# A change to a kernel

A Trainium2 kernel in raw Bass. Each change is traced through the code before it is run; then its result is given, and at the end why.

## The inputs

From the reference program:

~~~python
D_MODEL = 1024
BATCH = 1
SEQ = 256
DEPTH = 1
DEC_BATCH = 1
DEC_SEQ = 256
PAST_LEN = 128
PLE_DIM = 256
EPS = 1e-6
CONV_K = 4
SSD_HEADS = 16
SSD_HEAD_DIM = 64
SSD_INNER = SSD_HEADS * SSD_HEAD_DIM
SSD_GROUPS = 4
SSD_STATE = 128
SSD_XBC = SSD_INNER + 2 * SSD_GROUPS * SSD_STATE
SSD_CHUNK = 128
GDN_HEADS = 8
GDN_HEAD_DIM = 128
GDN_INNER = GDN_HEADS * GDN_HEAD_DIM
GDN_CHUNK = 64
PEER_HEADS = 8
PEER_KEYS = 128
PEER_EXPERTS = PEER_KEYS * PEER_KEYS
PEER_QDIM = 256
PEER_TOPK = 16
PEER_BLOCK = 128
IN_SIZES = (SSD_INNER, SSD_XBC, 2 * SSD_HEADS, 3 * GDN_INNER, GDN_INNER, 2 * GDN_HEADS, 2 * GDN_HEADS, D_MODEL, D_MODEL)
IN_COLS = sum(IN_SIZES)
IN_SPLITS = tuple(int(s) for s in np.cumsum(IN_SIZES)[:-1])
kernel_name = 'hybrid_bissd_bigdn_peer_encoder'
~~~

The reference program's inputs, by name, type and shape:

~~~text
x_prompt: float32 [1, 256, 1024]
x_sample: float32 [1, 256, 1024]
p_prompt: float32 [1, 1, 256, 256]
p_sample: float32 [1, 1, 256, 256]
norm_mix: float32 [1, 1024]
w_in: float32 [1, 1024, 9280]
ssd_conv_w: float32 [1, 4, 2048]
ssd_conv_b: float32 [1, 2048]
ssd_a_log: float32 [1, 2, 16]
ssd_dt_bias: float32 [1, 2, 16]
ssd_d: float32 [1, 16]
ssd_norm: float32 [1, 1024]
w_ssd_out: float32 [1, 1024, 1024]
gdn_conv_w: float32 [1, 4, 3072]
gdn_a_log: float32 [1, 2, 8]
gdn_dt_bias: float32 [1, 2, 8]
gdn_norm: float32 [1, 128]
w_gdn_out: float32 [1, 1024, 1024]
w_out: float32 [1, 1024, 1024]
norm_ffn: float32 [1, 1024]
peer_query: float32 [1, 1024, 2048]
peer_keys: float32 [1, 8, 2, 128, 128]
expert_u: float32 [1, 16384, 1024]
expert_v: float32 [1, 16384, 1024]
norm_ple: float32 [1, 1024]
w_ple_gate: float32 [1, 1024, 1024]
w_ple_proj: float32 [1, 256, 1024]
norm_final: float32 [1024]
~~~

## The kernel

This version passes the check below. Parts that the changes do not touch are left out, as marked.

~~~python
import collections
import numpy as np
import concourse.bass as bass
from concourse import mybir
from concourse.alu_op_type import AluOpType as ALU
ACT = mybir.ActivationFunctionType
AX = mybir.AxisListType
F32 = mybir.dt.float32
F32R = mybir.dt.float32r
U32 = mybir.dt.uint32
P = 128
SEQS = 2
L = 256
T = SEQS * L
TT = T // P
TS = L // P
D = 1024
KT = D // P
PLE = 256
EPS = 1e-6
# ... lines 21 to 23 left out
PEER_H, PEER_K, TOPK = 8, 128, 16
NHZ = 2 * PEER_H
HK = PEER_H * TOPK
CW = 512
N_CONV = (SSD_H * SSD_P + 2 * SSD_G * SSD_N + 3 * GDN_H * GDN_D) // P
NEG = -3.0e38
DENSE = 3
# ... lines 31 to 45 left out
def squares():
    p, c = np.arange(P)[:, None], np.arange(P)[None, :]
    m = {"eye": p == c, "ones": p == p + 0 * c, "le": p <= c, "ge": p >= c, "lt": p < c, "gt": p > c, "iota": c + 0 * p}
    for b in (1, 2, 4, 8, 16, 32, 64):
        m[f"lvl{b}"] = (p // (2 * b) == c // (2 * b)) & (p // b != c // b)
    return np.concatenate([np.broadcast_to(m[k], (P, P)).astype(np.float32) for k in SQUARES], axis=1)
# ... lines 52 to 64 left out
    def done(self, ins):
        self.k += 1
        ins.then_inc(self.sem, 1)
        self.eng.wait_ge(self.sem, self.value())
# ... lines 69 to 74 left out
    def take(self, name, shape, dt=F32):
        size = 4 * int(np.prod(shape[1:]))
        size += -size % 32
        assert self.at + size <= self.end, (name, self.at + size - self.end)
        t = self.nc.alloc_sbuf_tensor_at(f"{name}_sb", shape, dt, offset=self.at)
        self.at += size
        return t
# ... lines 82 to 93 left out
def build(nc, ins, outs):
# ... lines 95 to 105 left out
    m.sq = r.take("squares", [P, len(SQUARES), P])
# ... lines 107 to 110 left out
    m.h = r.take("h", [P, TT, D])
    m.h_region = lambda: Region(nc, h_at, h_at + 16 * KB)
    rows_at = r.at
    m.nh = r.take("n_high", [P, KT, T], F32R)
    m.nl = r.take("n_low", [P, KT, T], F32R)
    m.rows = nc.alloc_sbuf_tensor_at("expert_rows_sb", [P, ROW_SLOTS, D], F32, offset=rows_at)
    m.stat = r.take("stat", [P, 3, TT])
    m.eps = r.take("eps", [P, 1])
    m.ps = nc.alloc_psum_tensor("ps", [P, 8, CW], F32)
    m.gate_pre = nc.dram_tensor("gate_pre", (SIDE, P, T), F32, kind="Internal").ap()
    m.gain_row = nc.dram_tensor("ple_gain_row", (1, D), F32, kind="Internal").ap()
# ... lines 122 to 125 left out
def products(pe, out, stationary, moving, ready=lambda k: None):
    n = len(stationary)
    for k, ((ah, al), (bh, bl)) in enumerate(zip(stationary, moving)):
        ready(k)
        pe.matmul(out, ah, bh, start=k == 0, stop=False)
        pe.matmul(out, ah, bl, start=False, stop=False)
        last = pe.matmul(out, al, bh, start=False, stop=k == n - 1)
    return last
# ... lines 134 to 142 left out
class NormT:
    def __init__(self, nc, m, region, tag, col):
        self.nc, self.m, self.col = nc, m, col
        self.xs = region.take(f"{tag}_scaled", [P, TT, D])
# ... lines 147 to 149 left out
    def act(self, act, ready=lambda tt: None, between=lambda: None):
        m = self.m
        for tt in range(TT):
            ready(tt)
            act.activation(self.xs[:, tt, :], m.h[:, tt, :], ACT.Square,
                           accum_out=m.stat[:, 0, tt:tt + 1]).then_inc(self.sq_done, 1)
        act.wait_ge(self.ms_done, 1)
        act.activation(m.stat[:, 2, :], m.stat[:, 1, :], ACT.Sqrt).then_inc(self.root_done, 1)
        between()
        for kt in range(KT):
            act.wait_ge(self.turned, kt + 1)
            act.activation(m.nh[:, kt, :], m.ps[:, kt, :], ACT.Copy,
                           scale=m.colp[:, self.col + kt:self.col + kt + 1]).then_inc(self.high_done, 1)
    def dve(self, dve):
        m, st = self.m, Steps(dve, self.vec)
        dve.wait_ge(self.sq_done, TT)
        dve.tensor_scalar(m.stat[:, 1, :], m.stat[:, 0, :], 1.0 / D, EPS, ALU.mult, ALU.add).then_inc(self.ms_done, 1)
        dve.wait_ge(self.root_done, 1)
        st.done(dve.reciprocal(m.stat[:, 0, :], m.stat[:, 2, :]))
# ... lines 169 to 171 left out
        for kt in range(KT):
            dve.wait_ge(self.high_done, kt + 1)
            dve.scalar_tensor_tensor(m.nl[:, kt, :], m.ps[:, kt, :], m.colp[:, self.col + kt:self.col + kt + 1],
                                     bits32(m.nh[:, kt, :]), ALU.mult, ALU.subtract).then_inc(self.out_done, 1)
# ... lines 176 to 183 left out
class NormTiles(NormT):
    def act(self, act, ready=lambda tt: None, between=lambda: None):
        m = self.m
        def squares(tt):
            ready(tt)
            act.activation(self.xs[:, tt, :], m.h[:, tt, :], ACT.Square,
                           accum_out=m.stat[:, 0, tt:tt + 1]).then_inc(self.sq_done, 1)
        def root(tt):
            act.wait_ge(self.ms_done, tt + 1)
            act.activation(m.stat[:, 2, tt:tt + 1], m.stat[:, 1, tt:tt + 1], ACT.Sqrt).then_inc(self.root_done, 1)
        squares(0)
        for tt in range(1, TT):
            squares(tt)
# ... lines 197 to 199 left out
        for kt in range(KT):
            act.wait_ge(self.turned, kt + 1)
            act.activation(m.nh[:, kt, :], m.ps[:, kt, :], ACT.Copy,
                           scale=m.colp[:, self.col + kt:self.col + kt + 1]).then_inc(self.high_done, 1)
    def dve(self, dve, ready=lambda: None):
        m, st = self.m, Steps(dve, self.vec)
        def mean(tt):
            dve.wait_ge(self.sq_done, tt + 1)
            dve.tensor_scalar(m.stat[:, 1, tt:tt + 1], m.stat[:, 0, tt:tt + 1], 1.0 / D, EPS, ALU.mult, ALU.add).then_inc(self.ms_done, 1)
        def scale(tt):
            dve.wait_ge(self.root_done, tt + 1)
            st.done(dve.reciprocal(m.stat[:, 0, tt:tt + 1], m.stat[:, 2, tt:tt + 1]))
# ... lines 212 to 219 left out
        for kt in range(KT):
            dve.wait_ge(self.high_done, kt + 1)
            dve.scalar_tensor_tensor(m.nl[:, kt, :], m.ps[:, kt, :], m.colp[:, self.col + kt:self.col + kt + 1],
                                     bits32(m.nh[:, kt, :]), ALU.mult, ALU.subtract).then_inc(self.out_done, 1)
def mixer_stages(nc, m):
    m.xt = m.region(AT_XT, AT_OG).take("ssd_tokens", [P, TT, D])
    m.og = m.region(AT_OG, AT_CH).take("gdn_tokens", [P, TT, D])
# ... lines 227 to 238 left out
def project_stage(nc, m):
# ... lines 240 to 277 left out
    squared, summed, rooted, inverted, spread, scaled = (
# ... lines 279 to 311 left out
    with nc.Block() as block:
        @block.sync
        def _(sp):
# ... lines 315 to 319 left out
            sq_src = m.ins["squares"].rearrange("p (n c) -> p n c", c=P)
# ... lines 321 to 326 left out
            for h in range(2):
                ks = slice(h * HALF, (h + 1) * HALF)
# ... lines 329 to 339 left out
        def _(pool):
            pool.memset(m.eps[:, :], EPS)
# ... lines 342 to 344 left out
            for h in range(2):
                ks = slice(h * HALF, (h + 1) * HALF)
# ... lines 347 to 357 left out
        def _(pe):
            def tile_product(t, ready=lambda k: None):
                j = (t // 2) % 2
                f = slice((t % 2) * P, (t % 2 + 1) * P)
# ... lines 362 to 365 left out
                products(pe, m.ps[:, t % BANKS, :], [(wh[:, j, k, f], wl[:, j, k, f]) for k in range(KT)],
                         [(m.nh[:, k, :], m.nl[:, k, :]) for k in range(KT)], ready).then_inc(prod, 1)
# ... lines 368 to 371 left out
            def spreads(t):
                for n in spreads_behind(t):
# ... lines 374 to 380 left out
                    for last, part in enumerate((norms_h, norms_l)):
                        ins = pe.matmul(m.ps[:, spread_bank(n), :], rows[:, n % NH, :], part[:, :], start=last == 0, stop=last == 1)
# ... lines 383 to 385 left out
            for t in range(N_CONV):
                tile_product(t, first if t == 0 else lambda k: None)
                if t == 1:
                    pe.wait_ge(small_low, 1)
                    products(pe, m.ps[0:64, 6, :], [(wsh[:, k, :], wsl[:, k, :]) for k in range(KT)],
                             [(m.nh[:, k, :], m.nl[:, k, :]) for k in range(KT)]).then_inc(small_prod, 1)
# ... lines 392 to 397 left out
                if k is not None:
                    if k == 0:
                        pe.wait_ge(made, 1)
                    if k == NH:
                        pe.wait_ge(rooted, 1)
                    pe.wait_ge(squared, k + 1)
# ... lines 404 to 428 left out
        def _(act):
# ... lines 430 to 432 left out
            def first_weights():
                for h in range(2):
                    ks = slice(h * HALF, (h + 1) * HALF)
# ... lines 436 to 438 left out
            def silu(t):
# ... lines 440 to 443 left out
                if k is not None:
# ... lines 445 to 447 left out
                    act.activation(s2[:, k % SQUARED, :], ct, ACT.Square).then_inc(squared, 1)
            def copies(t):
                for g in turns_behind(t):
                    if g % 2 == 0:
                        _, out, half, tt = turn(g)
                        act.wait_ge(turned, g + 1)
                        act.activation(out[:, tt, half * CW:(half + 1) * CW], m.ps[:, 6, :], ACT.Copy).then_inc(copied[0], 1)
# ... lines 455 to 458 left out
            for t in range(N_CONV):
# ... lines 460 to 474 left out
                if t == 3:
# ... lines 476 to 480 left out
                    act.activation(m.small[:, :, 48:64], m.small[:, :, 48:64], ACT.Sigmoid)
                for n in range(2):
                    if t == NORMS_AT[n]:
                        act.wait_ge(summed, (n + 1) * NH)
                        act.activation(norms[:, :], m.ps[:, 4, :], ACT.Sqrt, bias=m.eps[:, 0:1]).then_inc(rooted, 1)
# ... lines 486 to 495 left out
        def _(dve):
# ... lines 497 to 499 left out
            def gates_first():
                dve.wait_ge(small_out, 1)
                dve.wait_ge(const_in, 32)
                sm.done(dve.tensor_tensor(z, m.small[:, :, 0:48], bias, ALU.add))
                sm.done(dve.tensor_scalar(nz, z, -1.0, None, ALU.mult))
                sm.done(dve.tensor_tensor(nz, nz, z, ALU.min))
            def gates_second():
                dve.wait_ge(exped, 2)
                sm.done(dve.tensor_scalar(nz, e, 2.0, None, ALU.add))
                sm.done(dve.reciprocal(nz, nz))
# ... lines 510 to 513 left out
                for c in co[-2:0:-1]:
                    sm.done(dve.scalar_tensor_tensor(q, q, c, e, ALU.add, ALU.mult))
                sm.done(dve.scalar_tensor_tensor(q, q, co[0], s, ALU.add, ALU.mult))
                sm.done(dve.tensor_scalar(z, z, 0.0, None, ALU.max))
                sm.done(dve.scalar_tensor_tensor(m.small[:, :, 0:48], q, 2.0, z, ALU.mult, ALU.add))
# ... lines 519 to 521 left out
            def copies(t):
                for g in turns_behind(t):
                    if g % 2 == 1:
                        _, out, half, tt = turn(g)
                        dve.wait_ge(turned, g + 1)
                        dve.tensor_copy(out[:, tt, half * CW:(half + 1) * CW], m.ps[:, 7, :]).then_inc(copied[1], 1)
# ... lines 528 to 533 left out
            for t in range(N_CONV):
# ... lines 535 to 538 left out
                for n in range(2):
                    if t == NORMS_AT[n] + 1:
                        dve.wait_ge(rooted, n + 1)
                        dve.reciprocal(norms[:, :], norms[:, :]).then_inc(inverted, 1)
# ... lines 543 to 555 left out
                for n, (k, lo, hi) in enumerate(((0, 2, 0), (1, 1, 0), (3, 0, 1))):
                    yy = y[:, :, lo:L - hi]
                    xx = x[:, :, 0:L - lo] if lo else x[:, :, hi:L]
                    op = dve.scalar_tensor_tensor(yy, xx, tap(t, k), yy, ALU.mult, ALU.add)
# ... lines 560 to 567 left out
class SideGates:
    PER = 2
    TRIPS = 4
    def __init__(self, m, tag, first, second=None):
# ... lines 572 to 574 left out
        slots = [[x.take(f"{tag}_gate_{part}{n}", [P, KT, P], F32R) for part in ("high", "low")] for n, x in enumerate((r, second)) if x]
        self.wh, self.wl = ([slots[b % len(slots)][part] for b in range(self.PER)] for part in range(2))
# ... lines 577 to 579 left out
    def sp(self, sp, beside=lambda q: None):
        n = self.PER * self.TRIPS
        sp.sem_inc(self.stored, 16)
        def load(q):
            chunk, f = divmod(self.first + q, 4)
            a, half = divmod(chunk, 2)
            src = self.m.ins["w_gates"][4 * a + 2 + half].rearrange("p (k n) -> p k n", n=CW)[:, :, f * P:(f + 1) * P]
# ... lines 587 to 610 left out
    def pe(self, pe, i, b, first, last):
# ... lines 612 to 615 left out
        for n in range(first, last):
            k, part = divmod(n, 3)
            ins = pe.matmul(m.ps[:, 7, :], (self.wl if part == 2 else self.wh)[b][:, k, :], (m.nl if part == 1 else m.nh)[:, k, :],
# ... lines 619 to 621 left out
def ssd_stage(nc, m):
# ... lines 623 to 637 left out
    bank = lambda s, n: m.ps[:, 3 * s + n, :]
    side = SideGates(m, "ssd", 0, regions[1])
    with nc.Block() as block:
# ... lines 641 to 731 left out
        def _(dve):
# ... lines 733 to 738 left out
            for g in range(SSD_G):
# ... lines 740 to 767 left out
                for s in range(SEQS):
# ... lines 769 to 772 left out
                    dve.tensor_tensor(xs[s], y, xs[s], ALU.add).then_inc(out_done[s], 1)
def gdn_stage(nc, m):
# ... lines 775 to 791 left out
    both = lambda x: x[:, 0:2, :]
# ... lines 793 to 814 left out
    with nc.Block() as block:
# ... lines 816 to 908 left out
        def _(dve):
# ... lines 910 to 913 left out
            with dve.Fori(0, TRIPS) as i:
# ... lines 915 to 917 left out
                for u in U:
# ... lines 919 to 925 left out
                    dve.tensor_tensor(both(at[u]), both(at[u]), at[u][:, 2:4, :], ALU.add).then_inc(a_made[u], 1)
# ... lines 927 to 951 left out
                for u in U:
# ... lines 953 to 957 left out
                    for n, it in enumerate(second):
                        t, c = TS * s + it % 2, bass.ds(i * HEADS + (hh + n * GDN_H), 1)
                        ks = whole4(u)
                        dve.scalar_tensor_tensor(z[u][:, n, :], ks[:, 2 * n, :], m.ned[:, n, t, c],
                                                 m.vt[:, t, bass.ds(i * (HEADS * P) + hh * P, P)], ALU.mult, ALU.add)
                        last = dve.tensor_scalar(oq[u][:, it % 2, :], ks[:, 2 * n + 1, :], m.edk[:, n, t, c], None, ALU.mult)
                    last.then_inc(z_done[u], 1)
                for u in U:
                    hh, s = lanes[u]
                    dve.wait_ge(o_done[u], i + 1)
                    dve.tensor_tensor(m.og[:, TS * s:TS * s + TS, bass.ds(i * (HEADS * P) + hh * P, P)], both(whole4(u)),
                                      oq[u][:, :, :], ALU.add).then_inc(out_done[u], 1)
# ... lines 970 to 1059 left out
class Stream:
    def __init__(self, m, raw, split, tag, chunks, pieces=False):
        self.m, self.chunks, self.whole = m, chunks, 1 if pieces else 0
        self.w = raw.take(f"{tag}_slots", [P, 2, KT // 2, CW])
        self.wh = split.take(f"{tag}_high", [P, 2, KT // 2, CW], F32R)
        self.wl = split.take(f"{tag}_low", [P, 2, KT // 2, CW], F32R)
        self.loaded = [m.sem(f"{tag}_slot{j}_loaded") for j in range(2)]
        self.high_done, self.low_done, self.used, self.prod = (m.sem(f"{tag}_{x}") for x in ("high", "low", "first_half_used", "products"))
# ... lines 1068 to 1070 left out
    def sp(self, sp, others=lambda n: None):
        for n in range(2 * len(self.chunks)):
            others(n)
            j, half = n % 2, KT // 2 * CW
            if n < self.whole:
                for k in range(KT // 2):
                    sp.dma_start(self.w[:, 0, k, :], self.chunks[0][:, k * CW:(k + 1) * CW]).then_inc(self.piece_in[k], 16)
# ... lines 1078 to 1083 left out
            sp.dma_start(self.w[:, j, :, :], src.rearrange("p (k n) -> p k n", n=CW)).then_inc(self.loaded[j], 16)
# ... lines 1085 to 1111 left out
    def pe(self, pe, pair, banks, free, x, token_major, ready=lambda kt: None):
        m = self.m
        for j in range(2):
# ... lines 1115 to 1117 left out
            for f in range(4):
                if j == 0:
                    free(f)
                c = slice(f * P, (f + 1) * P)
# ... lines 1122 to 1138 left out
MergeStage = collections.namedtuple("MergeStage", "vector sync gpsimd scalar tensor prod m_low add mixed_in all_products added")
def merge_programs(m):
# ... lines 1141 to 1152 left out
    zt = r.take("silu_z", [P, 4, CW])
    sqs = r.take("mixer_squares", [P, 2, D])
    sg = r.take("sig_gate", [P, 2, 4, CW])
# ... lines 1156 to 1159 left out
    (silu, gated, squared, reduced, meaned, rooted, dve_s, scaled, turned, t_high, t_out, sig, mixed, m_high, m_low, added) = (
        m.sem(f"merge_{x}") for x in ("silu", "z_multiplied", "squared", "reduced", "meaned", "rooted", "dve_steps", "scaled",
                                      "turned", "turned_high", "turned_low", "gate_sigmoid", "mixed", "merged_high",
                                      "merged_low", "added"))
    n_x = (m.nh, m.nl)
    FIRST = (4, 6)
    OUT = 8
    def add(dve, n, tt):
        dve.wait_ge(prod, 4 * (OUT + n) + tt + 1)
        v = m.h[:, tt, n * CW:(n + 1) * CW]
        dve.tensor_tensor(v, v, m.ps[:, 4 * n + tt, :], ALU.add).then_inc(added, 1)
    def sync(sp):
        def gates(k):
            if k >= 2:
                sp.wait_ge(mixed, 4 * (k - 1))
            for f in range(4):
                sp.dma_start(sg[:, k % 2, f, :], m.gate_pre[4 * k + f]).then_inc(gate_in[k % 2], 16)
        def others(n):
            if n == 4:
                gates(0)
                gates(1)
# ... lines 1181 to 1184 left out
            if n in (2 * FIRST[1], 2 * FIRST[1] + 2):
                gates(n // 2 - FIRST[1] + 2)
# ... lines 1187 to 1210 left out
    def scalar(act):
        def squares(a, first):
            for tt in range(TT):
                n = first + tt
                if n >= 2:
                    act.wait_ge(reduced, n - 1)
                act.activation(sqs[:, tt % 2, :], y[a][:, tt, :], ACT.Square).then_inc(squared, 1)
        def z(p):
            for tt in range(TT):
                g = 4 * p + tt
                act.wait_ge(prod, g + 1)
                if g >= 4:
                    act.wait_ge(gated, g - 3)
                act.activation(zt[:, tt, :], m.ps[:, 4 * (p % 2) + tt, :], ACT.Silu).then_inc(silu, 1)
        def sigmoids(k):
            act.wait_ge(gate_in[k % 2], 64 * (k // 2 + 1))
            for f in range(4):
                act.activation(sg[:, k % 2, f, :], sg[:, k % 2, f, :], ACT.Sigmoid).then_inc(sig, 1)
        stream.high(act, 0)
        stream.high(act, 1)
        squares(1, 0)
        for p in range(2):
            stream.act(act, p, lambda: z(p))
        act.wait_ge(gated, 8)
        squares(0, TT)
        act.wait_ge(meaned, 1)
        act.activation(ss[:, :, :, :], ss[:, :, :, :], ACT.Sqrt).then_inc(rooted, 1)
# ... lines 1238 to 1251 left out
    def vector(dve):
        st = Steps(dve, dve_s)
        def reduce(a, first):
            for tt in range(TT):
                dve.wait_ge(squared, first + tt + 1)
                dve.tensor_reduce(ss[:, a, tt, 0:G[a]], sqs[:, tt % 2, :].rearrange("p (g c) -> p g c", g=G[a]),
                                  AX.X, ALU.add).then_inc(reduced, 1)
        def times_z(a):
            for g in range(8 * a, 8 * a + 8):
                dve.wait_ge(silu, g + 1)
                n = (g // 4) % 2
                v = y[a][:, g % 4, n * CW:(n + 1) * CW]
                dve.tensor_tensor(v, v, zt[:, g % 4, :], ALU.mult).then_inc(gated, 1)
        def scale(a):
            dve.wait_ge(gated, 8 * (a + 1))
            for tt in range(TT):
                v = y[a][:, tt, :].rearrange("p (g c) -> p g c", g=G[a])
                dve.tensor_tensor(v, v, ss[:, a, tt, 0:G[a]].unsqueeze(2).broadcast_to([P, G[a], D // G[a]]),
# ... lines 1270 to 1276 left out
        for a in range(2):
            last = dve.tensor_scalar(ss[:, a, :, 0:G[a]], ss[:, a, :, 0:G[a]], G[a] / D, EPS, ALU.mult, ALU.add)
        last.then_inc(meaned, 1)
        dve.wait_ge(rooted, 1)
        st.done(dve.reciprocal(ss[:, :, :, :], ss[:, :, :, :]))
        scale(0)
        times_z(1)
        for a in range(2):
# ... lines 1285 to 1291 left out
            for n in range(2):
                for f in range(4):
                    o, gate = mT[:, 4 * n + f, :], sg[:, n, f, :]
                    dve.wait_ge(sig, 4 * (2 * a + n) + f + 1)
                    dve.wait_ge(prod, 4 * (FIRST[a] + n) + f + 1)
                    if a == 0:
                        dve.tensor_tensor(o, m.ps[:, 4 * n + f, :], gate, ALU.mult).then_inc(mixed, 1)
                    else:
                        st.done(dve.tensor_tensor(gate, m.ps[:, 4 * n + f, :], gate, ALU.mult))
                        dve.tensor_tensor(o, o, gate, ALU.add).then_inc(mixed, 1)
# ... lines 1302 to 1307 left out
        for tt in range(TT):
            add(dve, 0, tt)
    return MergeStage(vector, sync, gpsimd, scalar, tensor, prod, m_low, add, 4 * OUT, 4 * (OUT + 2), added)
# ... lines 1311 to 1320 left out
class FfnNorm(NormT):
    def act(self, act, merge):
        m = self.m
        for tt in range(TT):
            act.wait_ge(merge.added, TT + tt + 1)
            act.activation(self.xs[:, tt, :], m.h[:, tt, :], ACT.Square,
                           accum_out=m.stat[:, 0, tt:tt + 1]).then_inc(self.sq_done, 1)
            act.wait_ge(self.ms_done, tt + 1)
            act.activation(m.stat[:, 2, tt:tt + 1], m.stat[:, 1, tt:tt + 1], ACT.Sqrt).then_inc(self.root_done, 1)
        for kt in range(KT):
            act.wait_ge(self.turned, kt + 1)
            act.activation(m.nh[:, kt, :], m.ps[:, kt, :], ACT.Copy,
                           scale=m.colp[:, self.col + kt:self.col + kt + 1]).then_inc(self.high_done, 1)
    def dve(self, dve, merge):
        m, st = self.m, Steps(dve, self.vec)
        def mean(tt):
            dve.wait_ge(self.sq_done, tt + 1)
            dve.tensor_scalar(m.stat[:, 1, tt:tt + 1], m.stat[:, 0, tt:tt + 1], 1.0 / D, EPS, ALU.mult, ALU.add).then_inc(self.ms_done, 1)
        def scale(tt):
            dve.wait_ge(self.root_done, tt + 1)
            st.done(dve.reciprocal(m.stat[:, 0, tt:tt + 1], m.stat[:, 2, tt:tt + 1]))
            for half in range(2):
                c = slice(half * CW, (half + 1) * CW)
                dve.tensor_scalar(self.xs[:, tt, c], m.h[:, tt, c], m.stat[:, 0, tt:tt + 1], None, ALU.mult).then_inc(self.scaled, 1)
        merge.add(dve, 1, 0)
        mean(0)
        scale(0)
        merge.add(dve, 1, 1)
        mean(1)
        for tt in range(2, TT):
            merge.add(dve, 1, tt)
# ... lines 1352 to 1354 left out
        for kt in range(KT):
            dve.wait_ge(self.high_done, kt + 1)
            dve.scalar_tensor_tensor(m.nl[:, kt, :], m.ps[:, kt, :], m.colp[:, self.col + kt:self.col + kt + 1],
                                     bits32(m.nh[:, kt, :]), ALU.mult, ALU.subtract).then_inc(self.out_done, 1)
    def pe(self, pe, merge):
# ... lines 1360 to 1362 left out
        for half in range(2):
            for tt in range(TT - 1):
                if half:
                    pe.wait_ge(merge.added, 2 * TT)
                else:
                    pe.wait_ge(merge.added, TT)
# ... lines 1369 to 1374 left out
class Query:
# ... lines 1376 to 1399 left out
    def pe(self, pe):
# ... lines 1401 to 1403 left out
        for p in range(4):
# ... lines 1405 to 1409 left out
            self.stream.pe(pe, p, 4 * (p % 2), free, (m.nh, m.nl), False, lambda kt: p or normed(kt))
# ... lines 1411 to 1447 left out
def up_stage(nc, m, g_dense, a_dense, down, opening, merge):
# ... lines 1449 to 1453 left out
    UNITS = PEER_H // UNIT
# ... lines 1455 to 1459 left out
    take = lambda name, shape, dt=F32: r.take(f"up_{name}", shape, dt)
# ... lines 1461 to 1464 left out
    best, pos, part = take("best", [P, PEER_H, TOPK]), take("pos", [P, PEER_H, TOPK], U32), take("part", [P, HK], U32)
    part_f, sums, token = take("part_f", [P, HK]), take("sums", [P, PEER_H]), take("token", [P, TT])
    chosen, at_f = take("chosen", [P, 2, HK]), take("place", [P, HK])
    gates, place = take("gates", [P, HK]), take("gate_at", [P, DENSE, HK], U32)
# ... lines 1469 to 1474 left out
    high, low, prod, gelu = sem("u_high_done"), sem("u_low_done"), sem("products"), sem("gelu_done")
    eu = m.ins["expert_u"]
    cells = g_dense.rearrange("j i t -> (j i t)").unsqueeze(1)
    gates_of = lambda tt, n: (gates[:, n * UK:(n + 1) * UK] if tt < DENSE else m.v_gate[:, tt - DENSE, n * UK:(n + 1) * UK])
    exp_at = []
    query = Query(nc, m, merge)
    def vector(dve):
        query.dve(dve)
        st = Steps(dve, dve_s)
# ... lines 1484 to 1507 left out
        st.done(dve.tensor_reduce(token[:, 0:1], sq(m, "gt"), AX.X, ALU.add))
        for tt in range(1, TT):
            dve.tensor_scalar(token[:, tt:tt + 1], token[:, 0:1], float(tt * P), None, ALU.add)
        for n in range(2):
            low_part()
        for tt in range(TT):
# ... lines 1514 to 1517 left out
            for n in range(UNITS):
                h0, h1 = n * UNIT, (n + 1) * UNIT
                ks, gs = slice(h0 * TOPK, h1 * TOPK), slice(h0 * G, h1 * G)
# ... lines 1521 to 1525 left out
                st.done(dve.tensor_tensor(grid(cand[:, gs]), tv[:, :, 0, :].unsqueeze(3).broadcast_to([P, UNIT, TOPK, TOPK]),
                                          tv[:, :, 1, :].unsqueeze(2).broadcast_to([P, UNIT, TOPK, TOPK]), ALU.add))
# ... lines 1528 to 1533 left out
                gate = heads(gates_of(tt, n))
                dve.tensor_tensor(gate, best[:, h0:h1, :], top1, ALU.subtract).then_inc(maxed, 1)
                exp_at.append(split[0])
                for z in range(2):
                    if z == 0:
                        st.done(dve.tensor_scalar(part[:, ks], flat(pos[:, h0:h1, :]), 4, None, ALU.logical_shift_right))
                    else:
                        st.done(dve.tensor_scalar(part[:, ks], flat(pos[:, h0:h1, :]), 15, None, ALU.bitwise_and))
                    st.done(dve.tensor_copy(part_f[:, ks], part[:, ks]))
# ... lines 1543 to 1547 left out
                    st.done(dve.tensor_reduce(chosen[:, z, ks], eq, AX.X, ALU.add))
# ... lines 1549 to 1551 left out
                st.done(dve.tensor_reduce(sums[:, h0:h1], gate, AX.X, ALU.add))
                st.done(dve.reciprocal(sums[:, h0:h1], sums[:, h0:h1]))
                st.done(dve.tensor_tensor(gate, gate, sums[:, h0:h1].unsqueeze(2).broadcast_to([P, UNIT, TOPK]), ALU.mult))
                st.done(dve.scalar_tensor_tensor(at_f[:, ks], second, float(P), first, ALU.mult, ALU.add))
                st.done(dve.scalar_tensor_tensor(at_f[:, ks], at_f[:, ks], float(TD if tt < DENSE else T),
                                                 token[:, tt:tt + 1].broadcast_to([P, UK]), ALU.mult, ALU.add))
                spent(1.5)
                if tt < DENSE:
                    dve.tensor_copy(place[:, tt, ks], at_f[:, ks])
                    for h in range(h0, h1):
                        before = slice(0, (h + 1) * TOPK)
                        for q in range(TOPK):
                            k = h * TOPK + q
                            last = dve.scalar_tensor_tensor(spare[:, q * HK:q * HK + (h + 1) * TOPK], at_f[:, before], at_f[:, k:k + 1],
                                                            gates[:, before], ALU.is_equal, ALU.mult, accum_out=summed[:, tt, k:k + 1])
# ... lines 1567 to 1570 left out
                else:
                    dve.tensor_copy(m.a_at[:, tt - DENSE, ks], at_f[:, ks])
                    st.done(dve.scalar_tensor_tensor(part_f[:, ks], first, float(PEER_K), second, ALU.mult, ALU.add))
# ... lines 1574 to 1632 left out
    def scalar(act):
# ... lines 1634 to 1639 left out
        for j in range(PEER_K):
            for c in range(TT * UNITS):
                if j == max(exp_at[c] - RING, 0):
                    gate = gates_of(c // UNITS, c % UNITS)
                    act.wait_ge(maxed, c + 1)
                    act.activation(gate, gate, ACT.Exp).then_inc(exped, 1)
# ... lines 1646 to 1659 left out
    def tensor(pe):
        query.pe(pe)
        query.bank_free(pe, 8 + RING - 1)
        with pe.Fori(0, BLOCKS) as i:
            for n in range(RING):
                pe.wait_ge(low, i * RING + (n + 1))
                pe.wait_ge(gelu, i * RING + (n + 1))
                products(pe, m.ps[:, n, :], [(uh[:, n, k, :], ul[:, n, k, :]) for k in range(KT)],
                         [(m.nh[:, k, :], m.nl[:, k, :]) for k in range(KT)]).then_inc(prod, 1)
# ... lines 1669 to 1694 left out
class DownLoads:
    def __init__(self, nc, m, g_dense, a_dense):
        r = m.region(AT_END - KB_DOWN, AT_END)
        self.v = r.take("down_v", [P, 2, DOWN_J, D])
        self.a, self.g = (r.take(f"down_{x}", [P, 2, DOWN_J, TD]) for x in ("gelu", "gates"))
        self.v_in, self.a_in, self.g_in = ([nc.alloc_semaphore(name=f"down_{x}{b}_loaded") for b in range(2)] for x in "vag")
        self.ev = m.ins["expert_v"].rearrange("p (j n) -> p j n", n=D)
# ... lines 1702 to 1706 left out
    def load_gates(self, sp, n, b):
        sp.dma_start(self.g[:, b, :, :], self.gd[:, bass.ds(n * DOWN_J, DOWN_J), :]).then_inc(self.g_in[b], 16)
TILE_ORDER = (3, 0, 1, 2)
def down_stage(nc, m, down, g_dense, a_dense):
    KP = PLE // P
    JB = DOWN_J
    NB = PEER_K // JB
    BANKS = 2 * DENSE
    r = m.region(AT_SCORES + KB_SELECTED, AT_END - KB_DOWN)
    take = lambda name, shape, dt=F32: r.take(f"down_{name}", shape, dt)
    v, a, g, v_in, a_in, g_in = down.v, down.a, down.g, down.v_in, down.a_in, down.g_in
    vh, vl, wh, wl = ([None, None] for _ in range(4))
    for b in range(2):
        vh[b], vl[b] = (take(f"v{b}_{x}", [P, JB, D], F32R) for x in ("high", "low"))
    wh[1], wl[1] = (take(f"w1_{x}", [P, JB, TD], F32R) for x in ("high", "low"))
    picked, w4 = take("picked_gelu", [P, PICK, HK]), take("picked_weights", [P, 2, PICK, JB])
    r = m.region(AT_SCORES + 80, AT_END - KB_DOWN)
    wp = take("w_ple_proj", [P, 2, KP, CW])
    wh[0], wl[0] = (take(f"w0_{x}", [P, JB, TD], F32R) for x in ("high", "low"))
# ... lines 1726 to 1732 stand in the diff
    by_k = lambda x: x.rearrange("p j n -> p (j n)").rearrange("p (k n) -> p k n", n=CW)
    pw, pwh, pwl = [by_k(v[:, b, :, :]) for b in range(2)], [by_k(x[:, :, :]) for x in vh], [by_k(x[:, :, :]) for x in vl]
    PIECE = 2
    PIECES = KT // PIECE
    sem = lambda name: m.sem(f"down_{name}")
    ple = lambda name: m.sem(f"ple_{name}")
    w_in = [ple(f"w{n}_loaded") for n in range(2)]
    (bank_done, whole, sq_done, ms_done, root_done, scaled, turned, n_high, n_low, high, low, gates, gate, p_done, added, squared,
     meaned, rooted, y_done, stored, p_in, gain_in, dve_s) = (
        ple(x) for x in ("bank_done", "tile_whole", "squares_done", "mean_done", "root_done", "scaled_done", "turned", "high_done",
                         "low_done", "w_high_done", "w_low_done", "gate_products", "gate", "projected", "added", "squared",
                         "meaned", "rooted", "y_done", "stored", "p_loaded", "gains_loaded", "dve_steps"))
    prod, weighed, w_high, w_low, v_high, v_low, picked_w, taken, zeroed = (
        sem(x) for x in ("products", "weighed", "w_high_done", "w_low_done", "v_high_done", "v_low_done",
# ... lines 1747 to 1752 stand in the diff
        return m.ps[:, ((6, 0, 2, 4)[x] + b), :].rearrange("p (a n) -> p a n", n=P)
    def gate_bank(x):
        return (6, 7, 0, 1)[x]
    opening = FirstBlock(down, vh, vl, wh, wl, v_high, v_low, weighed, w_high, w_low)
    merge = merge_programs(m)
    up = up_stage(nc, m, g_dense, a_dense, down, opening, merge)
    with nc.Block() as block:
        @block.sync
        def _(sp):
            merge.sync(sp)
            up.sync(sp)
            with sp.Fori(1, NB // 2) as i:
                for b in range(2):
                    sp.wait_ge(w_low, i * (2 * JB) + (b - 1) * JB)
                    down.load_gelus(sp, i * 2 + b, b)
                    down.load_gates(sp, i * 2 + b, b)
                    sp.wait_ge(v_low, i * (2 * JB) + (b - 1) * JB)
                    down.load_v(sp, i * 2 + b, b)
            sp.dma_start(pT[:, :, :], m.ins["p_t"].rearrange("p (k t) -> p k t", t=T)).then_inc(p_in, 16)
            sp.dma_start(wp[:, :, :, :].rearrange("p n k c -> p n (k c)"), m.ins["w_ple_proj"].rearrange("n p c -> p n c")).then_inc(p_in, 16)
            for n in range(2):
                sp.wait_ge(v_low, (NB - 1 + n) * JB)
                sp.dma_start(pw[n], m.ins["w_ple_gate"][n].rearrange("p (k n) -> p k n", n=CW)).then_inc(w_in[n], 16)
            sp.wait_ge(w_low, NB * JB)
            sp.dma_start(gain[:, :], m.gain_row.broadcast_to([P, D])).then_inc(gain_in, 16)
            sp.dma_start(gain_out[:, :], m.ins["norm_final"].broadcast_to([P, D])).then_inc(gain_in, 16)
            for x, tt in enumerate(TILE_ORDER):
                for h in range(2 if x == TT - 1 else 1):
                    c = slice(h * CW, (h + 1) * CW) if x == TT - 1 else slice(0, D)
# ... lines 1782 to 1811 left out
        def _(dve):
# ... lines 1813 to 1831 left out
            def rows(i, b):
                n = i * 2 + b
                dve.wait_ge(picked_w, n + 1)
                for u in range(PICK):
                    for q in range(JB):
# ... lines 1837 to 1839 left out
                        dve.scalar_tensor_tensor(out, m.rows[:, s, :], w4[:, b, u, q:q + 1], out, ALU.mult, ALU.add).then_inc(taken, 1)
# ... lines 1841 to 1856 left out
            def add_tile(tt):
                for half in range(2):
                    q = 2 * tt + half
                    dve.wait_ge(bank_done, q + 1)
                    y = m.h[:, tt, half * CW:(half + 1) * CW]
                    last = dve.tensor_tensor(y, y, m.ps[:, q, :], ALU.add)
                last.then_inc(whole, 1)
            def mean(x):
                dve.wait_ge(sq_done, x + 1)
                dve.tensor_scalar(m.stat[:, 1, x:x + 1], m.stat[:, 0, x:x + 1], 1.0 / D, EPS, ALU.mult, ALU.add).then_inc(ms_done, 1)
            def scale(x):
                dve.wait_ge(root_done, x + 1)
                st.done(dve.reciprocal(m.stat[:, 0, x:x + 1], m.stat[:, 2, x:x + 1]))
                dve.scalar_tensor_tensor(xs[:, x % 2, :], m.h[:, TILE_ORDER[x], :], m.stat[:, 0, x:x + 1], gain[:, :],
                                         ALU.mult, ALU.mult).then_inc(scaled, 1)
            def weights_low(n):
                for k in range(PIECES):
                    dve.wait_ge(high, n * PIECES + k + 1)
                    ks = slice(k * PIECE, (k + 1) * PIECE)
                    dve.tensor_tensor(pwl[n][:, ks, :], pw[n][:, ks, :], bits32(pwh[n][:, ks, :]), ALU.subtract).then_inc(low, 1)
            def normed_low(x):
                t = slice(TILE_ORDER[x] * P, (TILE_ORDER[x] + 1) * P)
                for b in range(2):
# ... lines 1880 to 1892 stand in the diff
                dve.tensor_scalar(fin[:, 3, x:x + 1], fin[:, 3, x:x + 1], 1.0 / D, EPS, ALU.mult, ALU.add).then_inc(meaned, 1)
            def final(x, c):
                y = m.h[:, TILE_ORDER[x], c]
                dve.scalar_tensor_tensor(y, y, fin[:, 0, x:x + 1], gain_out[:, c], ALU.mult, ALU.mult).then_inc(y_done, 1)
            dve.wait_ge(taken, HK * PICK + 2)
            dve.tensor_tensor(m.h[:, DENSE:TT, :], m.h[:, DENSE:TT, :], odd[:, :, :], ALU.add).then_inc(whole, 1)
            weights_low(0)
            mean(0)
            dve.wait_ge(gain_in, 32)
            scale(0)
            add_tile(0)
            mean(1)
            scale(1)
            add_tile(1)
            normed_low(0)
            mean(2)
            scale(2)
            add_tile(2)
            normed_low(1)
            weights_low(1)
            mean(3)
# ... lines 1914 to 1931 stand in the diff
        @block.scalar
        def _(act):
            merge.scalar(act)
            up.scalar(act)
            for j in range(JB // 2, JB):
                opening.weight_high(act, j)
            act.wait_ge(v_in[1], 16)
            for j in range(JB):
                act.activation(vh[1][:, j, :], v[:, 1, j, :], ACT.Copy).then_inc(v_high, 1)
                act.wait_ge(weighed, JB + j + 1)
                act.activation(wh[1][:, j, :], a[:, 1, j, :], ACT.Copy).then_inc(w_high, 1)
            with act.Fori(1, NB // 2) as i:
                for b in range(2):
                    act.wait_ge(v_in[b], i * 16 + 16)
                    act.wait_ge(prod, i * 2 + (b + 1))
                    for j in range(JB):
                        act.activation(vh[b][:, j, :], v[:, b, j, :], ACT.Copy).then_inc(v_high, 1)
                        act.wait_ge(weighed, i * (2 * JB) + (b * JB + j + 1))
                        act.activation(wh[b][:, j, :], a[:, b, j, :], ACT.Copy).then_inc(w_high, 1)
            def weights_high(n):
                act.wait_ge(w_in[n], 16)
                for k in range(0, KT, PIECE):
                    act.activation(pwh[n][:, k:k + PIECE, :], pw[n][:, k:k + PIECE, :], ACT.Copy).then_inc(high, 1)
            def stats(x):
                act.wait_ge(whole, x + 1)
                act.activation(xs[:, x % 2, :], m.h[:, TILE_ORDER[x], :], ACT.Square, accum_out=m.stat[:, 0, x:x + 1]).then_inc(sq_done, 1)
                act.wait_ge(ms_done, x + 1)
                act.activation(m.stat[:, 2, x:x + 1], m.stat[:, 1, x:x + 1], ACT.Sqrt).then_inc(root_done, 1)
            def normed_high(x):
                act.wait_ge(turned, x + 1)
# ... lines 1962 to 1977 stand in the diff
            stats(1)
            normed_high(0)
            stats(2)
            normed_high(1)
            act.wait_ge(bank_done, BANKS)
            weights_high(1)
            stats(3)
            normed_high(2)
            gate_of(0)
            normed_high(3)
            for x in range(1, TT):
# ... lines 1989 to 2004 stand in the diff
            up.tensor(pe)
            pe.sem_inc(prod, 2)
            def tile(q):
                tt, half = divmod(q, 2)
                return slice(tt * P, (tt + 1) * P), slice(half * CW, (half + 1) * CW)
            def three(b, j, q, start=False, stop=False):
                t, c = tile(q)
                pe.matmul(m.ps[:, q, :], wh[b][:, j, t], vh[b][:, j, c], start=start, stop=False)
                pe.matmul(m.ps[:, q, :], wh[b][:, j, t], vl[b][:, j, c], start=False, stop=False)
                return pe.matmul(m.ps[:, q, :], wl[b][:, j, t], vh[b][:, j, c], start=False, stop=stop)
            def block_products(i, b, stop=False):
                n = i * 2 + b
                pe.wait_ge(v_low, n * JB + JB)
                pe.wait_ge(w_low, n * JB + JB)
                for q in range(BANKS):
                    for j in range(JB):
                        last = three(b, j, q, stop=stop and j == JB - 1)
                last.then_inc(prod, 1)
            for j in range(JB):
                pe.wait_ge(v_low, j + 1)
                pe.wait_ge(w_low, j + 1)
                for q in range(BANKS):
                    if j == 0 and q < 4:
                        pe.wait_ge(up.gelu, PEER_K + q + 1)
                    last = three(0, j, q, start=j == 0)
            last.then_inc(prod, 1)
            block_products(0, 1)
            with pe.Fori(1, NB // 2 - 1) as i:
                for b in range(2):
                    block_products(i, b)
            block_products(NB // 2 - 1, 0)
            def turn(x):
                pe.wait_ge(scaled, x + 1)
# ... lines 2038 to 2044 stand in the diff
                    pe.wait_ge(n_low, 2 * x + 2)
                else:
# ... lines 2047 to 2054 stand in the diff
                        pe.wait_ge(added, x + 1)
                    else:
                        pe.wait_ge(p_in, 32)
                    for k in range(KP):
                        last = pe.matmul(m.ps[:, 2 + x, :], pT[:, k, tt * P:(tt + 1) * P], wp[:, n, k, :], start=k == 0, stop=k == KP - 1)
                    last.then_inc(p_done, 1)
            pe.wait_ge(v_low, NB * JB)
            pe.wait_ge(w_low, NB * JB)
            for q in range(BANKS):
                for j in range(JB):
                    last = three(1, j, q, stop=j == JB - 1)
                last.then_inc(bank_done, 1)
                if q == 3:
                    turn(0)
            turn(1)
            gate_product(0)
            turn(2)
            gate_product(1)
            turn(3)
            gate_product(2)
            gate_product(3)
            projections(0)
            gate_product(4)
# ... lines 2078 to 2084 stand in the diff
                                           .reshape(w.shape[1] // CW, P, -1))
    cols = lambda v: v.reshape(-1, P).T
    w = f["w_in"][0]
    at = np.cumsum([0, 1024, 2048, 32, 3072, 1024, 16, 16, 1024, 1024])
    part = lambda n: w[:, at[n]:at[n + 1]]
    conv_w = np.concatenate([part(1), part(3)], axis=1)
    gates = np.concatenate([part(0), part(7), part(4), part(8)], axis=1)
    small = np.concatenate([part(2), part(5), part(6)], axis=1)
    taps = np.concatenate([f["ssd_conv_w"][0], f["gdn_conv_w"][0]], axis=1)
    bias = np.concatenate([f["ssd_conv_b"][0], np.zeros(3 * GDN_H * GDN_D, np.float32)])
    conv = np.concatenate([taps, bias[None]], axis=0).reshape(5, N_CONV, P).transpose(2, 1, 0).reshape(P, -1)
    colp = np.concatenate([conv, cols(f["norm_mix"][0]), cols(f["norm_ffn"][0]), cols(f["norm_ple"][0]),
                           cols(f["ssd_norm"][0]), cols(f["gdn_norm"][0])], axis=1)
    rowp = np.concatenate([f["ssd_dt_bias"][0].ravel(), f["gdn_dt_bias"][0].ravel(), f["ssd_a_log"][0].ravel(),
                           f["gdn_a_log"][0].ravel(), f["ssd_d"][0]])[None]
    eu = f["expert_u"][0].reshape(P, PEER_K, KT, P)
    ev = f["expert_v"][0].reshape(P, PEER_K * D)
    keys = f["peer_keys"][0].reshape(NHZ, PEER_K, P).transpose(2, 0, 1).reshape(P, NHZ * PEER_K)
    d = {
# ... lines 2104 to 2106 left out
        "squares": squares(), "halves": halves(), "norm_final": f["norm_final"][None], "column_params": colp, "row_params": rowp,
        "w_conv": np.ascontiguousarray(conv_w.reshape(KT, P, -1, 2 * P).transpose(2, 1, 0, 3)).reshape(-1, P, KT * 2 * P),
        "w_gates": chunk(gates),
# ... lines 2110 to 2114 left out
        "expert_u": eu.transpose(1, 3, 2, 0).reshape(PEER_K, P, D),
# ... lines 2116 to 2118 left out
def program(nc, arrays):
    ins = {k: nc.dram_tensor(k, a.shape, F32, kind="ExternalInput").ap() for k, a in arrays.items()}
    outs = [nc.dram_tensor(n, (1, L, D), F32, kind="ExternalOutput").ap() for n in ("y_prompt", "y_sample")]
# ... lines 2122 to 2130 left out
~~~

## The check

Each version is built for the chip and then run in the instruction-level simulator with its race detector on. The run must end, and the outputs must be finite and agree with the reference within bounds. A version can fail by a data race, a semaphore race, a deadlock, NaN or inf, wrong values, a read of memory that it has not written, or a refusal by the build. The simulator fills memory that was never written with NaN and refuses most reads of bytes that still belong to an earlier tile.

## Change 1, to the kernel above

~~~diff
--- before.py
+++ after.py
@@ -1726,7 +1726,7 @@
     pT, odd = take("p_t", [P, KP, T]), take("odd_rows_sum", [P, PICK, D])
     sums = lambda u: (m.h[:, DENSE + u, :], odd[:, u, :])
     m.sems += v_in + a_in + g_in
-    fin = take("final_stat", [P, 4, TT])
+    fin = take("final_stat", [P, 6, TT])
     o = m.region(AT_END - KB_DOWN + 32, AT_END)
     xs, sg = o.take("ple_norm_scaled", [P, 2, D]), o.take("ple_gate", [P, TT, CW])
     gain, gain_out = o.take("ple_gain", [P, D]), o.take("final_gain", [P, D])
@@ -1747,6 +1747,7 @@
                          "picked_weights_done", "rows_taken", "odd_zeroed"))
     row_in = [sem(f"row{s}_gathered") for s in range(ROW_SLOTS)]
     gelu_in = [sem(f"gelu{b}_gathered") for b in range(2)]
+    LAST_GATE, HALVED = 2 * TT - 1, CW // 2
     gelus = a_dense.rearrange("j i t -> (j i t)").unsqueeze(1)
     experts = m.ins["expert_v"].rearrange("p (j n) -> (p j) n", n=D)
     def turn_bank(x, b):
@@ -1880,13 +1881,13 @@
                     dve.wait_ge(n_high, 2 * x + b + 1)
                     dve.tensor_tensor(m.nl[:, 4 * b:4 * b + 4, t], turn_bank(x, b), bits32(m.nh[:, 4 * b:4 * b + 4, t]),
                                       ALU.subtract).then_inc(n_low, 1)
-            def gated(g):
+            def gated(g, c=slice(0, CW), part=0):
                 n, x = divmod(g, TT)
-                dve.wait_ge(gate, g + 1)
+                dve.wait_ge(gate, g + part + 1)
                 dve.wait_ge(p_done, g + 1)
-                st.done(dve.tensor_tensor(sg[:, x, :], m.ps[:, 2 + x, :], sg[:, x, :], ALU.mult))
-                y = m.h[:, TILE_ORDER[x], n * CW:(n + 1) * CW]
-                dve.tensor_tensor(y, y, sg[:, x, :], ALU.add).then_inc(added, 1)
+                st.done(dve.tensor_tensor(sg[:, x, c], m.ps[:, 2 + x, c], sg[:, x, c], ALU.mult))
+                y = m.h[:, TILE_ORDER[x], n * CW + c.start:n * CW + c.stop]
+                return dve.tensor_tensor(y, y, sg[:, x, c], ALU.add).then_inc(added, 1)
             def final_mean(x):
                 dve.wait_ge(squared, TT + x + 1)
                 st.done(dve.tensor_tensor(fin[:, 3, x:x + 1], fin[:, 0, x:x + 1], fin[:, 1, x:x + 1], ALU.add))
@@ -1914,18 +1915,29 @@
             scale(3)
             normed_low(2)
             normed_low(3)
-            for x in range(2 * TT - 1):
+            for x in range(TT + 2):
                 gated(x)
-            for x in range(TT - 1):
+            for x in range(2):
                 final_mean(x)
             dve.wait_ge(rooted, 1)
-            st.done(dve.reciprocal(fin[:, 0, 0:TT - 1], fin[:, 2, 0:TT - 1]))
+            st.done(dve.reciprocal(fin[:, 0, 0:2], fin[:, 2, 0:2]))
             final(0, slice(0, D))
-            gated(2 * TT - 1)
             final(1, slice(0, D))
-            final_mean(TT - 1)
+            gated(TT + 2)
+            final_mean(2)
+            dve.wait_ge(rooted, 2)
+            st.done(dve.reciprocal(fin[:, 0, 2:3], fin[:, 2, 2:3]))
+            gated(LAST_GATE, slice(0, HALVED))
             final(2, slice(0, D))
-            dve.wait_ge(rooted, 2)
+            dve.wait_ge(squared, LAST_GATE + 1)
+            st.done(dve.tensor_tensor(fin[:, 3, TT - 1:TT], fin[:, 0, TT - 1:TT], fin[:, 1, TT - 1:TT], ALU.add))
+            gated(LAST_GATE, slice(HALVED, CW), 1)
+            dve.wait_ge(added, LAST_GATE + 2)
+            y = m.h[:, TILE_ORDER[TT - 1], CW + HALVED:D]
+            st.done(dve.scalar_tensor_tensor(sg[:, 0, HALVED:CW], y, 1.0, y, ALU.mult, ALU.mult, accum_out=fin[:, 4, TT - 1:TT]))
+            st.done(dve.tensor_tensor(fin[:, 3, TT - 1:TT], fin[:, 3, TT - 1:TT], fin[:, 4, TT - 1:TT], ALU.add))
+            dve.tensor_scalar(fin[:, 3, TT - 1:TT], fin[:, 3, TT - 1:TT], 1.0 / D, EPS, ALU.mult, ALU.add).then_inc(meaned, 1)
+            dve.wait_ge(rooted, 4)
             st.done(dve.reciprocal(fin[:, 0, TT - 1:TT], fin[:, 2, TT - 1:TT]))
             for h in range(2):
                 final(TT - 1, slice(h * CW, (h + 1) * CW))
@@ -1962,16 +1974,19 @@
                 t = slice(TILE_ORDER[x] * P, (TILE_ORDER[x] + 1) * P)
                 for b in range(2):
                     act.activation(m.nh[:, 4 * b:4 * b + 4, t], turn_bank(x, b), ACT.Copy).then_inc(n_high, 1)
-            def gate_of(g):
-                act.wait_ge(gates, g + 1)
+            def gate_of(g, c=slice(0, CW), part=0):
+                act.wait_ge(gates, g + part + 1)
                 if g >= TT:
                     act.wait_ge(added, g - TT + 1)
-                act.activation(sg[:, g % TT, :], m.ps[:, gate_bank(g % TT), :], ACT.Sigmoid).then_inc(gate, 1)
-            def squares(g):
+                act.activation(sg[:, g % TT, c], m.ps[:, gate_bank(0 if part else g % TT), c], ACT.Sigmoid).then_inc(gate, 1)
+            def squares(g, c=slice(0, CW)):
                 n, x = divmod(g, TT)
                 act.wait_ge(added, g + 1)
-                act.activation(pw[0][:, g, :], m.h[:, TILE_ORDER[x], n * CW:(n + 1) * CW], ACT.Square,
+                act.activation(pw[0][:, g, c], m.h[:, TILE_ORDER[x], n * CW + c.start:n * CW + c.stop], ACT.Square,
                                accum_out=fin[:, n, x:x + 1]).then_inc(squared, 1)
+            def roots(x0, x1):
+                act.wait_ge(meaned, x1)
+                act.activation(fin[:, 2, x0:x1], fin[:, 3, x0:x1], ACT.Sqrt).then_inc(rooted, 1)
             act.wait_ge(prod, NB + 1)
             weights_high(0)
             stats(0)
@@ -1989,16 +2004,19 @@
                 gate_of(x)
             for x in range(TT):
                 squares(x)
-            for x in range(TT - 1):
+            for x in range(2):
                 gate_of(TT + x)
-            for x in range(TT - 1):
+            for x in range(2):
                 squares(TT + x)
-            act.wait_ge(meaned, TT - 1)
-            act.activation(fin[:, 2, 0:TT - 1], fin[:, 3, 0:TT - 1], ACT.Sqrt).then_inc(rooted, 1)
-            gate_of(2 * TT - 1)
-            squares(2 * TT - 1)
-            act.wait_ge(meaned, TT)
-            act.activation(fin[:, 2, TT - 1:TT], fin[:, 3, TT - 1:TT], ACT.Sqrt).then_inc(rooted, 1)
+            roots(0, 2)
+            gate_of(TT + 2)
+            squares(TT + 2)
+            roots(2, 3)
+            gate_of(LAST_GATE, slice(0, HALVED))
+            squares(LAST_GATE, slice(0, HALVED))
+            gate_of(LAST_GATE, slice(HALVED, CW), 1)
+            act.activation(fin[:, 5, 0:1], fin[:, 3, 0:1], ACT.Sqrt).then_inc(rooted, 1)
+            roots(TT - 1, TT)
         @block.tensor
         def _(pe):
             merge.tensor(pe)
@@ -2038,7 +2056,7 @@
                 for kt in range(KT):
                     last = pe.transpose(turn_bank(x, kt // 4)[:, kt % 4, :], xs[:, x % 2, kt * P:(kt + 1) * P], sq(m, "eye"))
                 last.then_inc(turned, 1)
-            def gate_product(g):
+            def gate_product(g, c=slice(0, CW), part=0):
                 n, x = divmod(g, TT)
                 t = slice(TILE_ORDER[x] * P, (TILE_ORDER[x] + 1) * P)
                 if n == 0:
@@ -2047,8 +2065,8 @@
                     pe.wait_ge(gate, x + 1)
                 if x == 0:
                     pe.wait_ge(low, (n + 1) * PIECES)
-                products(pe, m.ps[:, gate_bank(x), :], [(m.nh[:, k, t], m.nl[:, k, t]) for k in range(KT)],
-                         [(pwh[n][:, k, :], pwl[n][:, k, :]) for k in range(KT)]).then_inc(gates, 1)
+                products(pe, m.ps[:, gate_bank(0 if part else x), c], [(m.nh[:, k, t], m.nl[:, k, t]) for k in range(KT)],
+                         [(pwh[n][:, k, c], pwl[n][:, k, c]) for k in range(KT)]).then_inc(gates, 1)
             def projections(n):
                 for x, tt in enumerate(TILE_ORDER):
                     if n:
@@ -2078,7 +2096,9 @@
             gate_product(5)
             projections(1)
             gate_product(6)
-            gate_product(7)
+            gate_product(LAST_GATE, slice(0, HALVED))
+            pe.wait_ge(gate, TT + 1)
+            gate_product(LAST_GATE, slice(HALVED, CW), 1)
 def layouts(**a):
     f = {k: np.asarray(v) for k, v in a.items()}
     chunk = lambda w: np.ascontiguousarray(w.reshape(w.shape[0] // P, P, w.shape[1] // CW, CW).transpose(2, 1, 0, 3)
~~~

### Trace

1. Hunks in order.
 - `fin` grows from 4 to 6 rows.
 - `LAST_GATE` = 7 and `HALVED` = 256 are new.
 - `gated` takes a column slice and a part (`gate`, `p_done`, `sg`, `m.h`, `added`).
 - The DVE tail is reordered around `squared`, `meaned`, `rooted` and `fin`, with a DVE square sum of the last 256 columns.
 - `gate_of` and `squares` take slices, and `roots` is new.
 - The ACT tail is reordered, with one extra Sqrt into `fin[:, 5, 0:1]`.
 - `gate_product` takes a slice and part; part 1 goes to `gate_bank(0)`.
 - The PE tail splits product 7 into two, with a wait on `gate` between.

2. Space. `fin` goes from 4*4*4 = 64 to 6*4*4 = 96 bytes per partition, both multiples of 32, so growth is 32 bytes. The region bounds are left out, so no total is formed. `o` is a separate region whose contents do not move.

3. PE, `gate` and banks. `gate_bank` is (6, 7, 0, 1). Product 7 part 0 has x = 3, so bank 1, columns 0:256, after `pe.wait_ge(gate, x + 1)`, value 4. The fourth `gate` increment comes from `gate_of(3)`, the last reader of bank 1. Part 1 writes bank 6, columns 256:512. Could it overwrite product 4 before ACT reads it? Product 4 lies in bank 6, and `gate_of(4)` makes the fifth increment. `pe.wait_ge(gate, TT + 1)` asks for 5, which is exactly that read.

4. Do simultaneous accesses meet in one bank? While PE writes bank 6, ACT may read bank 1 for part 0, and DVE reads `m.ps[:, 2 + x, c]` with x = 3, bank 5. These are three different banks. While PE writes bank 1, ACT may read banks 6, 7 or 0 for gates 4 to 6, and DVE reads banks 2 to 4. There is no meeting.

5. Accumulation bits. The Trainium skill's PSUM page says the first matmul clears bits over the whole 2 KiB bank but not the data. Part 1's start clears bank 6, where no other group is open. Its 24 matmuls cover only columns 256:512, and `gate_of` reads only those. Part 0 has a bank to itself. Both outputs stay within one bank, and the moving slice `pwh[n][:, k, c]` has 256 contiguous columns, matching the output.

6. `gates` and ACT. Products 0 to 6 give 7, part 0 gives 8, part 1 gives 9. `act.wait_ge(gates, g + part + 1)` asks 8 and then 9. The bank expression is the same as PE's. The `sg[:, 3, c]` overwrite waits for `added` >= 4, which is `gated(3)` done reading that slot. `gate` becomes 8 and then 9, and `gated` asks `g + part + 1`, again 8 and 9. `p_done` >= 8 is met by `projections(1)`, earlier in PE's order than product 6.

7. The run by hand, first part. DVE does `gated(0..5)`, `added` = 6. ACT does `gate_of(4)`, `gate_of(5)`, `squares(4)`, `squares(5)`; `squared` = 6. `projections(1)` needs `added` up to 4 only, so `gated(4)` gets its `p_done`. `final_mean(0)` and `final_mean(1)` wait for 5 and 6 and raise `meaned` to 2. `roots(0, 2)` waits for 2 and raises `rooted` to 1. DVE inverts entries 0 and 1 and does `final` on both tiles, whose ACT reads ended by `squared` 6.

8. Middle. `gated(6)` needs `gate` 7. ACT's `gate_of(6)` follows `roots(0, 2)`, already satisfied. `added` = 7, `squares(6)` gives `squared` 7, `final_mean(2)` gives `meaned` 3, and `roots(2, 3)` gives `rooted` 2, which DVE waits for. No cycle appears here.

9. Last. `gated(7, 0:256)` makes `added` 8; `squares(7, 0:256)` waits for 8 and makes `squared` 8, summing columns 512:768 into `fin[:, 1, 3]`. DVE runs `final(2)`, waits for 8, and adds `fin` rows 0 and 1 into row 3. ACT goes on to `gate_of(7, part 1)` without a further DVE wait, so `gate` reaches 9; DVE's second half makes `added` 9. `dve.wait_ge(added, LAST_GATE + 2)` asks 9, the completion of the very add whose result `y` reads. The same-engine read-after-write, which the VectorE page says needs a semaphore, is therefore covered.

10. Does the row sum cover all of the tile? Row 0 holds columns 0:512, row 1 holds 512:768, and the DVE square holds `CW + HALVED:D` = 768:1024. Row 4 is added once, then scaled by 1/D with EPS. `scalar_tensor_tensor` computes (y*1.0)*y in fp32, with an `accum_out` form already used for `summed`. Each step is followed by `st.done`, so rows 3 and 4 are read complete.

11. The scratch output `sg[:, 0, 256:512]`: who else uses it? ACT's `gate_of(4)` wrote it before `gated(4)`, and `gated(4)`'s add, which read it, raised `added` to 5, covered by the wait for 9. Nobody reads it afterwards. Both inputs are the same tile, so their start quadrants agree.

12. The extra Sqrt reads `fin[:, 3, 0:1]`, written by `final_mean(0)` before `meaned` 2, for which ACT already waited. DVE at that time writes only column 3 of rows 3 and 4. `fin[:, 5, 0:1]` has no reader. It raises `rooted` to 3, so `roots(3, 4)` raises it to 4. Could DVE's last wait pass on the dummy? `dve.wait_ge(rooted, 4)` needs both. The wait for 2 precedes the dummy's increment in count, and every `rooted` increment comes from ACT's in-order queue.

13. `meaned`: two, one, then one after the square sum, total 4; `roots(TT - 1, TT)` waits for 4. `y_done` is still incremented once for tiles 0, 1, 2 and twice for 3, in the same order. SP's waits on it are left out.

14. The `pw[0][:, 7, 0:256]` scratch write stays within the former write to that slot. Removed whole-row waits are replaced above: the old `meaned` 3 by 2 and 3, the old `rooted` 2 by 4.

15. Weighing. The riskiest new access is PE's second-half product into bank 6, closed by `pe.wait_ge(gate, TT + 1)`; next is DVE's read of `y`, closed by the wait on `added` 9. Counts agree on all three engines and the sum covers 1024 columns. What remains open is unseen region slack for 32 bytes. The forecast is that the version passes.

Verdict before the run: it passes the check (chance of passing: 91 in 100).

### Result

The version passed the check. It also gave the right result on a Trainium2 chip.

## Why change 1 passed

A near version failed with a data race:

~~~text
PsumBankConflict: PSUM bank conflict (core 0): Activation READ(ps) and the earlier PE WRITE(ps) both use PSUM bank 1, partitions 0-31, and nothing orders them: the earlier instruction is PE instruction #9896 and engine Activation is only synchronized with PE instructions through #9872.
Prior Instruction I-14596 :  PE Matmult out=[dt.float32@ps_set+768:[[4096, 128], [1, 256]]] in=[dt.float32r@down_v1_high_sb_5311_set+3840:[[4096, 128], [1, 256]], dt.float32r@n_low_sb_55_set+3840:[[4096, 128], [1, 128]]] start_tensor_calc=False stop_tensor_calc=True tile_size=(128, 128) tile_position=(0, 0)  update:S[ple_gate_products]++1
[cut]
~~~

From that version to this one:

~~~diff
--- before.py
+++ after.py
@@ -1979,5 +1979,5 @@
                 if g >= TT:
                     act.wait_ge(added, g - TT + 1)
-                act.activation(sg[:, g % TT, c], m.ps[:, gate_bank(g % TT), c], ACT.Sigmoid).then_inc(gate, 1)
+                act.activation(sg[:, g % TT, c], m.ps[:, gate_bank(0 if part else g % TT), c], ACT.Sigmoid).then_inc(gate, 1)
             def squares(g, c=slice(0, CW)):
                 n, x = divmod(g, TT)
@@ -2057,5 +2057,5 @@
                     last = pe.transpose(turn_bank(x, kt // 4)[:, kt % 4, :], xs[:, x % 2, kt * P:(kt + 1) * P], sq(m, "eye"))
                 last.then_inc(turned, 1)
-            def gate_product(g, c=slice(0, CW)):
+            def gate_product(g, c=slice(0, CW), part=0):
                 n, x = divmod(g, TT)
                 t = slice(TILE_ORDER[x] * P, (TILE_ORDER[x] + 1) * P)
@@ -2066,5 +2066,5 @@
                 if x == 0:
                     pe.wait_ge(low, (n + 1) * PIECES)
-                products(pe, m.ps[:, gate_bank(x), c], [(m.nh[:, k, t], m.nl[:, k, t]) for k in range(KT)],
+                products(pe, m.ps[:, gate_bank(0 if part else x), c], [(m.nh[:, k, t], m.nl[:, k, t]) for k in range(KT)],
                          [(pwh[n][:, k, c], pwl[n][:, k, c]) for k in range(KT)]).then_inc(gates, 1)
             def projections(n):
@@ -2098,5 +2098,6 @@
             gate_product(6)
             gate_product(LAST_GATE, slice(0, HALVED))
-            gate_product(LAST_GATE, slice(HALVED, CW))
+            pe.wait_ge(gate, TT + 1)
+            gate_product(LAST_GATE, slice(HALVED, CW), 1)
 def layouts(**a):
     f = {k: np.asarray(v) for k, v in a.items()}
~~~

The place where this could most easily break is the split of the last gate product. PE issues the second half directly behind the first, while ACT reads the first half for its Sigmoid.

In the near version both halves used `gate_bank(x)` with x = 3, which is bank 1. The message's write starts at element 768 = 512 + 256, that is bank 1, columns 256:512. ACT was ordered only through #9872. That is 24 instructions (8 × 3 matmuls) before #9896, so likely the last matmul of the first half. The inherited `pe.wait_ge(gate, x + 1)` asks only for 4, already met by `gate_of(3)`. Disjoint columns do not help: the Trainium skill's PSUM page states that a TensorE write and a ScalarE read of one bank and quadrant collide at any address. The message applies the same rule.

Here `gate_bank(0 if part else x)` puts the second half in bank 6, and ACT reads it there through the same expression. Bank 6 still held product 4, whose reader `gate_of(4)` makes the fifth `gate` increment. `pe.wait_ge(gate, TT + 1)` waits for exactly that read. The near version on a chip was not run.

The trace in hindsight. The forecast was right. Steps 3 and 4 decided it: bank 6 for the second half, `gate` at 5 before it is overwritten, and PE, ACT and DVE in separate banks. Step 4 is incomplete for the time when PE writes bank 6: a `gate` of 5 still lets ACT read banks 7 and 0 for gates 5 and 6, and DVE banks 2 to 4, besides the banks it names; none of these is bank 6, so its conclusion stands. Step 10 is false in "Each step is followed by `st.done`": the final scaling by 1.0 / D ends in `.then_inc(meaned, 1)`, and its reader is ACT, which waits for `meaned` 4. The other recounted numbers hold, among them 24 matmuls, `gate` 9, `added` 9, `meaned` 4 and `rooted` 4. Two doubts rested on left-out lines: the region's room for 32 more bytes of `fin`, and SP's waits on `y_done`. The pass settles both for this build.

To carry over. When a matmul output is split so that one half is read while the other is computed, check that the halves lie in different PSUM banks (or at least different quadrants), not merely different columns, and that PE waits for the last reader of the bank and quadrant it moves into.
